# A change to a kernel

A Trainium2 kernel in Tile. Each change is traced through the code before it is run; then its result is given, and at the end why.

## The inputs

From the reference program:

~~~python
D_MODEL = 1024
BATCH = 1
SEQ = 1024
DEPTH = 2
N_MIXERS = 2
N_A_LAYERS = (DEPTH + 1) // 2
N_B_LAYERS = DEPTH // 2
CHUNK = 128
GATE_WIDTH = D_MODEL
GATE_GROUPS = 8
GATE_GROUP_DIM = GATE_WIDTH // GATE_GROUPS
WINDOW_DILATIONS = ((128, 1), (512, 4), (2048, 16))
N_DIL_GROUPS = len(WINDOW_DILATIONS)
ATT_HEADS = 8
HEAD_DIM = 64
ATT_WIDTH = ATT_HEADS * HEAD_DIM
N_BUCKETS = 32
MAX_EXACT = N_BUCKETS // 2
REL_MAX_DISTANCE = max(w for w, _ in WINDOW_DILATIONS)
D_FF = 4 * D_MODEL
EPS = 1e-6
NEG_INF = -1e30
kernel_name = "interleaved_gmlp_dilated_attention_trunk"
_drawn_inputs = setup_inputs
def setup_inputs(seed: int = 0) -> dict:
    key = jax.random.key(seed)
    ks = jax.random.split(key, 16)
    f32 = jnp.float32
    nrm = lambda k, shape, s: jax.random.normal(k, shape, f32) * s
    qkv_cols = 3 * N_DIL_GROUPS * ATT_HEADS * HEAD_DIM
    return {
        "x": jax.random.normal(ks[0], (BATCH, SEQ, D_MODEL), f32),
        "mix_norm_g": 1.0 + nrm(ks[1], (DEPTH, D_MODEL), 0.05),
        "mlp_norm_g": 1.0 + nrm(ks[2], (DEPTH, D_MODEL), 0.05),
        "final_norm_g": 1.0 + nrm(ks[3], (D_MODEL,), 0.05),
        "a_w_in": nrm(ks[4], (N_A_LAYERS, D_MODEL, 2 * GATE_WIDTH), D_MODEL ** -0.5),
        "a_ln_g": 1.0 + nrm(ks[5], (N_A_LAYERS, GATE_WIDTH), 0.05),
        "a_ln_b": nrm(ks[6], (N_A_LAYERS, GATE_WIDTH), 0.02),
        "a_w_s": nrm(ks[7], (N_A_LAYERS, GATE_GROUPS, CHUNK, CHUNK), CHUNK ** -0.5),
        "a_b_s": 1.0 + nrm(ks[8], (N_A_LAYERS, GATE_GROUPS, CHUNK), 0.1),
        "a_w_out": nrm(ks[9], (N_A_LAYERS, GATE_WIDTH, D_MODEL), GATE_WIDTH ** -0.5),
        "b_w_qkv": nrm(ks[10], (N_B_LAYERS, D_MODEL, qkv_cols), D_MODEL ** -0.5),
        "b_w_out": nrm(ks[11], (N_B_LAYERS, ATT_WIDTH, D_MODEL), ATT_WIDTH ** -0.5),
        "rel_bias": nrm(ks[12], (N_BUCKETS, N_DIL_GROUPS * ATT_HEADS), 0.5),
        "w_up": nrm(ks[13], (DEPTH, D_MODEL, D_FF), D_MODEL ** -0.5),
        "w_down": nrm(ks[14], (DEPTH, D_FF, D_MODEL), D_FF ** -0.5),
    }
def setup_inputs(seed=0):
    import zlib
    import numpy as np
    out = dict(_drawn_inputs(seed))
    spreads = {}
    factors = {'a_ln_g': 2.7, 'a_ln_b': 6.621}
    for name, (base, spread) in spreads.items():
        noise = np.random.default_rng([zlib.crc32(name.encode()), seed]).standard_normal(out[name].shape)
        drawn = base * np.exp(spread * noise) if base else spread * noise
        out[name] = __import__('jax').numpy.asarray(drawn.astype(out[name].dtype))
    for name, factor in factors.items():
        out[name] = (out[name] * factor).astype(out[name].dtype)
    return out
~~~

## The kernel

This version passes the check below. Parts that the changes do not touch are left out, as marked.

~~~python
from contextlib import ExitStack
import numpy as np
import concourse.bass as bass
import concourse.tile as tile
from concourse import mybir
from concourse._compat import with_exitstack
from concourse.masks import make_identity
F32 = mybir.dt.float32
F32R = mybir.dt.float32r
AF = mybir.ActivationFunctionType
ALU = mybir.AluOpType
PSUM = bass.MemoryType.PSUM
DRAM = bass.MemoryType.DRAM
P = 128
D = 1024
S = 1024
HALF = 512
KT = D // P
EPS = 1e-6
NEG = 1e30
BIG = 3.0e38
DIL = (1, 4, 16)
VEC = 384
def half(s):
    return slice(s * HALF, (s + 1) * HALF)
def blk(b, n=1):
    return slice(b * P, (b + n) * P)
class Event:
    def __init__(self):
        self.t = None
class Flow:
    def __init__(self):
        self.t, self.side = 0.0, []
    def add(self, gen, after=0.0):
        self.side.append([gen, (None, self.t + after)])
    def pe(self, ns):
        self.t += ns
    def ready(self, s):
        ev, at = s[1]
        if ev is None:
            return at
        return None if ev.t is None else ev.t + at
# ... lines 43 to 48 left out
    def pump(self):
        while True:
            for s in self.side:
                at = self.ready(s)
                if at is not None and at <= self.t:
                    self.step(s)
                    break
            else:
                return
    def run(self, ns):
        self.t += ns
        self.pump()
    def until(self, there):
        while not there():
            at = [a for a in (self.ready(s) for s in self.side) if a is not None]
            self.t = max(self.t, min(at))
            self.pump()
    def drain(self):
        while self.side:
            at = [a for a in (self.ready(s) for s in self.side) if a is not None]
            self.t = max(self.t, min(at))
            self.pump()
ORDER = (1, 2, 0)
COL = 0.422
# ... lines 73 to 86 stand in the diff
    psm = ctx.enter_context(tc.tile_pool(name="psm", bufs=MMB, space=PSUM))
    psa = ctx.enter_context(tc.tile_pool(name="psa", bufs=8 - MMB, space=PSUM))
# ... lines 89 to 99 stand in the diff
        def __init__(self, t):
            self.hi, self.lo = t[:, 0, :], t[:, 1, :]
        def split(self, src):
            n = src.shape[1]
            split(self.hi[:, 0:n], self.lo[:, 0:n], src)
            return self
        def both(self):
            return self.hi, self.lo
    def pair(name="y"):
        return Pair(slot((P, 2, HALF), F32R, name))
    def wpair(name="wp"):
        return Pair(wpool.tile([P, 2, HALF], F32R, tag="w", name=name))
    def raw():
        return tpool.tile([P, HALF], F32, tag="r", name="r", bufs=4)
    def load(src, t=None):
        src, n = src if isinstance(src, list) else [src], 0
        t = raw() if t is None else t
        for x in src:
            nc.sync.dma_start(t[:, n:n + x.shape[1]], x)
            n += x.shape[1]
        return t[:, 0:n]
    def mm_bank():
        return psm.tile([P, HALF], F32, tag="mm", name="mm")
    def at_bank():
        return psa.tile([P, HALF], F32, tag="at", name="at")
# ... lines 125 to 132 left out
        flow.pe(TRANSPOSE)
    vec = const.tile([P, 7, KT], F32, name="vec")
    nc.scalar.dma_start(vec, vecs)
    ident = const.tile([P, P], F32, name="ident")
    make_identity(nc, ident)
    ones = const.tile([P, P], F32, name="ones")
    nc.vector.memset(ones, 1.0)
    scalars = small.tile([P, 2], F32, name="scalars", bufs=1)
# ... lines 141 to 147 stand in the diff
    def weight(src):
        lo = wpool.tile([P, D], F32R, tag="w", name="wlo")
        hi = wpool.tile([P, D], F32R, tag="w", name="whi")
        for i in range(2):
            split(hi[:, half(i)], lo[:, half(i)], load(src[:, half(i)]))
        return hi, lo
    def mm(bank, w, cols, x, ks=None):
        hi, lo = w
        n = len(cols)
        for k in range(n) if ks is None else ks:
            c = cols[k]
            flow.until(lambda: len(x) > k)
            matmul(bank, hi[:, c], x[k][0], start=(k == 0), stop=False)
            matmul(bank, hi[:, c], x[k][1], start=False, stop=False)
            matmul(bank, lo[:, c], x[k][0], start=False, stop=(k == n - 1))
            flow.pump()
    KCOLS = [blk(k) for k in range(KT)]
    def rsqrt(src, scale, out=None):
        n = src.shape[1]
        sd = small.tile([P, n], F32, tag="sd", name="sd")
        nc.scalar.activation(sd, src, AF.Sqrt, bias=eps, scale=scale)
        v = small.tile([P, n], F32, tag="rv", name="rv")
        nc.vector.tensor_scalar(v, src, scale, EPS, op0=ALU.mult, op1=ALU.add)
# ... lines 171 to 178 left out
    class Square:
# ... lines 180 to 182 left out
        def add(self, k):
            sq = temp()[:, 0:self.n]
            nc.scalar.activation(sq, h[k][:, self.cols], AF.Square)
            if k == 0:
                self.acc = sq
                self.parts = [sq]
            elif k < KT - 1:
                nc.gpsimd.tensor_tensor(self.acc, self.acc, sq, op=ALU.add)
            elif self.n < HALF:
                self.parts.append(sq)
            else:
                nc.vector.tensor_tensor(self.acc, self.acc, sq, op=ALU.add)
        def rms(self, out=None):
            ps = at_bank()
# ... lines 197 to 203 left out
    class Direct(Square):
# ... lines 205 to 207 left out
        def add(self, k):
            sq = temp()[:, 0:self.n]
            nc.scalar.activation(sq, h[k][:, self.cols], AF.Square)
            self.parts.append(sq)
            if k > 1:
                self.sum(k - 2)
        def sum(self, k):
            for b, ps in enumerate(self.ps):
                matmul(ps[:, 0:1], self.parts[k][:, blk(b)], ones[:, 0:1], passes=2, start=k == 0, stop=k == KT - 1)
        def rms(self, out=None):
# ... lines 218 to 229 left out
    def normed(sq, gi, out):
# ... lines 231 to 233 left out
        for k in range(KT):
            t = temp()
            nc.vector.scalar_tensor_tensor(t, h[k][:, sq.cols], vec[:, gi, k:k + 1], pb, op0=ALU.mult, op1=ALU.mult)
            hi, lo = pair().both()
# ... lines 238 to 240 left out
    def start_norm(sq, gi):
        out = []
        flow.add(normed(sq, gi, out), LAT["sum"])
        return out
    def add_h(o, cols, ps):
        x = h[o][:, cols]
        nc.vector.tensor_tensor(x, x, ps, op=ALU.add)
    LAG = 3
    def lagged(n, load, w, cols, out, ys):
        lag = len(w)
        for s in range(2):
            b = [at_bank() if s or m >= MMB else mm_bank() for m in range(lag)]
            for k in range(len(cols)):
                for m in range(lag):
                    mm(b[m], w[m], cols, ys[s], (k,))
                    if k == len(cols) - 1:
                        out(m, s, b[m])
        for m in range(lag, n):
            both(load(m), cols, ys, lambda s, b: out(m, s, b))
    def both(w, cols, ys, out):
        for s in range(2):
            b = mm_bank()
            mm(b, w, cols, ys[s])
            out(s, b)
    SEVEN = (5, 6, 1, 7, 3, 2, 4)
    def three(bank, w, c, x, start, stop, own=slice(0, HALF), **kw):
        matmul(bank, w.hi[:, c], x.hi[:, own], start=start, stop=False, **kw)
        matmul(bank, w.hi[:, c], x.lo[:, own], start=False, stop=False, **kw)
        matmul(bank, w.lo[:, c], x.hi[:, own], start=False, stop=stop, **kw)
    def product(bank, w, xs, more=False):
        for k, x in enumerate(xs):
            three(bank, w, blk(k), x, not more and k == 0, k == len(xs) - 1, skip_group_check=True)
            flow.pump()
    class Weights:
        def __init__(self, src, own=None, place=None):
            self.own, self.place = own or raw, place or wpair
            self.w = {}
            self.r = {ij: load(src(*ij), self.own()) for ij in ((1, 0), (1, 1), (0, 0), (0, 1))}
        def __getitem__(self, p):
            return self.w[p]
        def split(self, p, src):
            self.w[p] = self.place().split(src)
        def steps(self):
            r, tt = self.r, nc.gpsimd.tensor_tensor
            self.split(4, r[1, 1])
            r3 = temp()[:, 0:r[0, 0].shape[1]]
            tt(r3, r[0, 0], r[1, 0], op=ALU.subtract)
            tt(r[1, 0], r[1, 0], r[1, 1], op=ALU.add)
            tt(r[1, 1], r[1, 0], r[0, 0], op=ALU.subtract)
            yield
            self.split(1, r[0, 0])
            tt(r[0, 0], r[0, 1], r[1, 1], op=ALU.subtract)
            yield
            for p, src in ((5, r[1, 0]), (6, r[1, 1]), (7, r3), (3, r[0, 0]), (2, r[0, 1])):
                self.split(p, src)
                yield
# ... lines 297 to 308 stand in the diff
            self.t = {1: self.blocks[0, 0], 2: self.blocks[1, 0], 3: self.blocks[1, 1], 4: [], 5: [], 6: [], 7: []}
            self.kept = []
        def first(self, sq, gi):
            r = sq.rms()
            yield LAT["rms"]
            pb = spread(r)
            for k in range(KT):
                if k < 4:
                    self.kept.append(slot((P, 2, HALF), F32, "keep"))
                y = self.kept[k % 4][:, k // 4, :]
                nc.vector.scalar_tensor_tensor(y, h[k][:, sq.cols], vec[:, gi, k:k + 1], pb, op0=ALU.mult, op1=ALU.mult)
                x = pair().split(y)
                yield LAT["tile"]
                self.blocks[k // 4, 0].append(x)
        def second(self, sq, gi):
            r = sq.rms()
            yield LAT["rms"]
# ... lines 326 to 345 left out
        def rest(self):
            for k, x in enumerate(self.kept):
                t3, t4 = x[:, 0, :], x[:, 1, :]
                if k == 3:
                    t4 = temp()
                    nc.gpsimd.tensor_copy(t4, x[:, 1, :])
                self.t[7].append(pair("t3").split(t3))
                self.t[4].append(pair("t4").split(t4))
    def start_terms(sq, s, gi, terms):
        flow.add((terms.second if s else terms.first)(sq, gi), LAT["sum"])
# ... lines 356 to 361 left out
    ys = [[], []]
    sq = [Square(half(0)), Square(half(1))]
    def load_x(s, k):
        nc.sync.dma_start(h[k][:, half(s)], xT[k * P:(k + 1) * P, half(s)])
    def scaled(s, k):
        x, g = h[k][:, half(s)], vec[:, 0, k:k + 1]
        hi, lo = pair().both()
# ... lines 369 to 372 left out
        nc.vector.scalar_tensor_tensor(lo, x, g, hi.bitcast(F32), op0=ALU.mult, op1=ALU.subtract)
# ... lines 374 to 379 left out
    def gate_weights():
        for i in range(2):
# ... lines 382 to 390 left out
            ps = at_bank()
# ... lines 392 to 398 left out
    def spatial():
        for n in range(8):
# ... lines 401 to 409 left out
            for i in range(2):
                t, hi, lo = temp(), rtemp(), rtemp()
# ... lines 412 to 416 left out
            for i in range(2):
                hi, lo = parts[i]
                ps = at_bank()
# ... lines 420 to 438 left out
    for gi, chunks in enumerate(((0, 1, 2), (3, 4, 5), (6, 7))):
        banks = {}
        for k in range(KT):
# ... lines 442 to 460 left out
            order = [(e, i, n, f) for i, n in enumerate(chunks) for f in range(2) for e in range(3)]
# ... lines 462 to 482 left out
    def u_split(s):
        out = []
        for m in range(8):
            hi, lo = pair().both()
# ... lines 487 to 491 left out
    for tiles in ((0, 1, 2), (3,), (4,), (5, 6, 7)):
        w = [weight(w_u[m]) for m in tiles]
        for s in range(2):
            for i, m in enumerate(tiles):
                b = mm_bank()
                mm(b, w[i], KCOLS, ys[s])
                flow.until(lambda: gated[4 * s + 3].t is not None)
                u_out(m, s, b)
            if tiles[-1] == 7:
                us.append(u_split(s))
    sq = [Square(half(0)), Square(half(1))]
    terms = Terms()
    for tiles in ((0, 1), (2,), (3,), (4, 5, 6, 7)):
        w = [weight(w_o[m]) for m in tiles]
        for s in range(2):
            for i, m in enumerate(tiles):
                b = mm_bank()
                mm(b, w[i], KCOLS, us[s])
                add_h(m, half(s), b)
                sq[s].add(m)
# ... lines 512 to 518 stand in the diff
            hidden[k, what] = dram.tile([P, HALF], F32, tag=f"hid{k}_{what}", name=f"hid{k}_{what}", bufs=1)
        return hidden[k, what]
    def kept(k, terms):
        for what, t in terms.items():
            nc.sync.dma_start(hidden_tile(k, what), t)
    def squared(t, src=None):
        nc.scalar.activation(t, t if src is None else src, AF.Relu)
        nc.scalar.activation(t, t, AF.Square)
    def hidden_terms(q, c11, c21, c12, c22, t2, store=True):
        t3 = spare()
        nc.vector.tensor_tensor(t3, c22, c12, op=ALU.subtract)
        nc.vector.tensor_tensor(c12, c12, c11, op=ALU.subtract)
        if store:
            kept(q, {1: c11, 3: c22, 7: t3, 5: c12})
        nc.vector.tensor_tensor(t2, c22, c12, op=ALU.subtract)
        t4 = spare()
        nc.vector.tensor_tensor(t4, c21, t2, op=ALU.subtract)
        if store:
            kept(q, {2: c21, 6: t2, 4: t4})
# ... lines 538 to 557 stand in the diff
                    squared(c[q, i, s], b)
                if s and i:
                    hidden_terms(q, c[q, 0, 0], c[q, 1, 0], c[q, 0, 1], c[q, 1, 1], c[q, 0, 0])
            if s == 0:
                w = up_weights(2)
                for _ in w.steps():
                    pass
        x.rest()
        for q in range(2, 16):
            down = Down(layer) if q == 15 else None
            wn = down.weights(0) if down else up_weights(q + 1)
            more = ahead(wn)
            more()
            d = at_bank()
            product(d, w[5], x.t[5])
            more()
            c22 = temp()
            nc.scalar.activation(c22, d, AF.Copy)
# ... lines 576 to 621 left out
    class Down:
# ... lines 623 to 640 left out
        def early(self, which):
            src = {}
            for n, p in enumerate(which):
                if n % 2 == 0:
                    two = slot((P, 2, HALF), F32, "hr")
# ... lines 646 to 651 left out
        def run(self, w):
            for t, (a, ks) in enumerate(self.todo):
                hs = {(i, s): h[a + 4 * i][:, half(s)] for i in range(2) for s in range(2)}
                wn = None
                if t < 17:
                    wn = self.weights(t + 1, **(dict(own=temp, place=pair) if t == 16 else {}))
                more = ahead(wn)
                more()
                def xs(p):
                    return [self.x[self.order[k]][p] for k in ks]
                def add(i, s, src, engine=nc.vector):
                    engine.tensor_tensor(hs[i, s], hs[i, s], src, op=ALU.add)
# ... lines 664 to 715 left out
        def close(self, last):
            for cols, after in last:
                s, n = cols.start // HALF, cols.stop - cols.start
                own = slice(cols.start - s * HALF, cols.stop - s * HALF)
                sq = (Direct if n < HALF and cols.stop == S else Square)(cols)
                for o in range(8):
                    b = mm_bank()
                    for j in range(2):
                        three(b[:, 0:n], self.we[o % 4], blk(2 * (o // 4) + j), self.xe[j, s], j == 0, j == 1, own)
                        flow.pump()
                    with tc.high_priority(offset=PRIO if isinstance(sq, Direct) else 0):
                        add_h(o, cols, b[:, 0:n])
                        sq.add(o)
                after(sq)
    tab = small.tile([33, 24], F32, name="tab", bufs=1)
    nc.vector.memset(tab[32:33, :], NEG)
    nc.scalar.dma_start(tab[0:32, :], rel)
    bvec = dram.tile([8, 3, VEC], F32, name="bvec", bufs=1)
    def bias_rows():
        for g in range(3):
            oh = temp()
            nc.scalar.dma_start(oh[0:33, 0:VEC], onehot[:, g, :])
            yield 12000
            ps = at_bank()
            matmul(ps[0:8, 0:VEC], tab[:, 8 * g:8 * g + 8], oh[0:33, 0:VEC], passes=4, start=True, stop=True)
            bv = temp()
# ... lines 742 to 754 stand in the diff
        w = 2 * P if g < 2 else P
        if g < 2:
            nc.sync.dma_start(rev.rearrange("p (a b) -> p a b", a=2),
                              bass.AP(tensor=bvec.tensor, offset=off, ap=[[1, P], [3 * VEC, 2], [1, 2 * P]]))
        else:
            nc.vector.memset(rev[:, 0:2 * P], NEG)
            for r in range(2):
                nc.sync.dma_start(
                    rev[64 * r:64 * r + 64, 0:2 * P].rearrange("p (a b) -> p a b", a=2)[:, :, 64 - 64 * r:128 - 64 * r],
                    bass.AP(tensor=bvec.tensor, offset=off + 64, ap=[[1, 64], [3 * VEC, 2], [1, 64]]))
        t = spare().rearrange("p (a b) -> p a b", a=2)
        src = rev[:, 0:2 * w]
        nc.vector.tensor_copy(t[:, :, 0:w], bass.AP(tensor=src.tensor, offset=src.offset + w - 1,
                                                    ap=[list(src.ap[0]), [w, 2], [-1, w]]))
        return t
    def permuted(t, s, g):
        d = DIL[g]
        if g == 0:
            return t[:, half(s)]
        n = HALF // d
# ... lines 775 to 799 stand in the diff
        for b in range(4):
            transpose(pt[:, blk(b)], src[:, blk(b)])
        p4 = pt.rearrange("p (b a c) -> p b a c", b=4, a=2)
        hi, lo = u.V[part][:, :, 0:4:3, :], u.V[part][:, :, 1:3, :]
        with tc.high_priority(offset=PRIO):
# ... lines 805 to 858 stand in the diff
        elif g == 1:
            keys = [(2 * j, 1), (2 * j, 2)]
        else:
            keys = [(2 * j - 1, 2) if j else (0, 1), (2 * j, 2)]
        at = [0, keys[0][1] * P]
        return keys, at, at[1] + keys[1][1] * P
    def scores(u, j):
        keys, at, width = geometry(u.g, j)
        sb = [at_bank(), at_bank()]
        for i in range(2):
            kc = blk(*keys[i])
            c = slice(at[i], at[i] + keys[i][1] * P)
            for a, b in ((0, 0), (0, 1), (1, 0)):
                for hd in range(2):
                    r = slice(64 * hd, 64 * hd + 64)
                    matmul(sb[hd][:, c], u.q[a][r, blk(2 * j + i)], u.k[b][r, kc],
                           start=(a == 0 and b == 0), stop=(a == 1))
        ps = []
        for hd in range(2):
            p = temp()
            for i in range(2):
# ... lines 880 to 883 left out
                nc.vector.tensor_tensor_reduce(out=p[:, c], in0=sb[hd][:, c], in1=bt, op0=ALU.add, op1=ALU.min,
                                               scale=1.0, scalar=BIG, accum_out=m)
# ... lines 886 to 888 left out
    def turned(u, j, ps, last=False):
        _, _, width = geometry(u.g, j)
# ... lines 891 to 900 left out
    def values(u, j, pts):
        keys, at, _ = geometry(u.g, j)
# ... lines 903 to 906 left out
        pv = at_bank()
        for hd in range(2):
            lst = list(parts.items())
            for n, (kb, cs) in enumerate(lst):
                pc, oc, w = cs[0][0], hd * 2 * P + cs[0][1], len(cs) * P
                tv, at_ = place(u.g, kb)
                va = u.V[tv][:, at_, 2 * hd:2 * hd + 2, :]
                for e in range(2):
                    matmul(pv[:, oc:oc + w], va, pts[hd][e][:, pc:pc + w], start=(hd == 0 and n == 0 and e == 0),
                           stop=(n == len(lst) - 1 and e == 1), skip_group_check=True)
        for hd in range(2):
            r, x = slice(64 * hd, 64 * hd + 64), slice(64 - 64 * hd, 128 - 64 * hd)
            o, c = u.N[r, 2 * j * P:(2 * j + 2) * P], slice(hd * 2 * P, (hd + 1) * 2 * P)
            nc.scalar.activation(o, pv[x, c], AF.Copy)
            nc.vector.tensor_tensor(o, o, pv[r, c], op=ALU.add)
    half_done = Event()
    def attention():
        seq = [(i, j) for i in range(NU) for j in range(4)]
        done = {}
        def begin(n):
# ... lines 927 to 932 stand in the diff
                flow.add(merge(u.hp, j // 2), LAT["soft"])
            if j == 3:
                u.scored.t = flow.t
                if u.g:
                    exchange(u)
            return flow.t
        yield U[0].qk, LAT["qk"]
        ts = begin(0)
        for n, (i, j) in enumerate(seq[:-4]):
            u = U[i]
            yield max(0.0, ts + LAT["soft"] - flow.t)
            ts = None
            pts = turned(u, j, done.pop(n))
            if n + 1 < len(seq):
                nu = U[seq[n + 1][0]]
                if nu.qk.t is not None and nu.qk.t + LAT["qk"] <= flow.t:
                    ts = begin(n + 1)
            yield LAT["turn"]
            yield u.v, 0
            if j == 0:
                if u.hp > 0:
                    yield merged[u.hp - 1, 1], 0
                u.N = slot(name="N")
            values(u, j, pts)
            if j == 3:
                u.pv.t = flow.t
            if u.g == 0 and j % 2:
                valued[u.hp, j // 2].t = flow.t
            if ts is None:
                yield nu.qk, LAT["qk"]
# ... lines 963 to 972 stand in the diff
            valued[u.hp, x].t = flow.t
        yield 600
        at[1] = begin(n0 + 1)
        for j in range(4):
            yield max(0.0, at[j] + LAT["soft"] - flow.t)
            yield half_done, 0
            pts[j] = turned(u, j, done.pop(n0 + j), True)
            if j < 2:
                at[j + 2] = begin(n0 + j + 2)
            if j % 2:
                flow.add(pair(j // 2), LAT["turn"] - 1000)
    ex = {}
    def exchange(u):
        g = u.g
        sc = dram.tile([S, 4], F32, tag=f"sc{g}", name=f"sc{g}")
        if g == 1:
            dst = sc.rearrange("(n q r) v -> q r n v", n=2, r=4)
            nc.sync.dma_start(dst, u.st.rearrange("p (r n) a b -> p r n (a b)", n=2))
        else:
            dst = sc.rearrange("(q b r) v -> r q b v", b=8, r=2)
# ... lines 993 to 998 left out
    def merge(hp, i):
# ... lines 1000 to 1022 left out
        def factors(g):
            fe = temp()
# ... lines 1025 to 1033 left out
        rest = None
        fe_ns = LAT["fe"] * (1.0 if hp == 3 else LAT["fex"])
        for g in (1, 2):
            fe = factors(g)
            yield fe_ns
            pb = spread_factors(fe)
            t = temp()
            nc.vector.tensor_tensor(own(t, g), permuted(us_[g].N, i, g), own(pb, g), op=ALU.mult)
            if rest is None:
                rest = t
            else:
                nc.vector.tensor_tensor(rest, rest, t, op=ALU.add)
        fe = factors(0)
        yield fe_ns
        yield valued[hp, i], 0
        N = us_[0].N[:, half(i)]
        pb = spread_factors(fe)
        with tc.high_priority(offset=PRIO):
# ... lines 1052 to 1071 stand in the diff
        if hp not in wbo:
            wbo[hp] = weight(w_bo[hp])
    def proj_mm(hp, i, m, b, start, stop):
        proj_load(hp)
        w, x = wbo[hp], outs[hp, i]
# ... lines 1077 to 1119 stand in the diff
        for k in {0: (1, 3, 5), 512: (0, 4), 768: (0,)}[sq.cols.start]:
            far[k] = temp().rearrange("p (k t) -> p k t", k=n)
            for i in range(n):
                nc.scalar.activation(far[k][:, i, :], h[k + i][:, sq.cols], AF.Copy, scale=vec[:, 4, k + i:k + i + 1])
        r = sq.rms()
        yield LAT["rms"]
        pb = spread(r)
        out = outT.rearrange("(k p) t -> p k t", p=P)
        pc = spare()[:, 0:sq.n] if far else None
        if far:
            nc.scalar.activation(pc, pb[:, 0:sq.n], AF.Copy)
        for k in range(0, KT, n):
            t = far[k] if k in far else temp().rearrange("p (k t) -> p k t", k=n)
            for i in range(n):
                if k in far:
                    nc.gpsimd.tensor_tensor(t[:, i, :], t[:, i, :], pc, op=ALU.mult)
                else:
                    nc.vector.scalar_tensor_tensor(t[:, i, :], h[k + i][:, sq.cols], vec[:, 4, k + i:k + i + 1],
                                                   pb[:, 0:sq.n], op0=ALU.mult, op1=ALU.mult)
# ... lines 1139 to 1161 left out
def kernel(**inputs):
# ... lines 1163 to 1167 left out
    qkv = a["b_w_qkv"][0].reshape(D, 3, 3, 4, P).transpose(0, 3, 2, 1, 4).reshape(D, 36 * P)
    up = a["w_up"].reshape(2, 2, 4, P, 2, 16, P).transpose(0, 5, 4, 1, 3, 2, 6).reshape(2, 16, 2, 2, P, HALF)
    dn = a["w_down"].reshape(2, 2, 16, P, 2, 4, P).transpose(0, 5, 4, 1, 3, 2, 6)
    arrays = {
        "xT": a["x"][0].T,
        "w_u": _stationary(w_in[:, :D]),
        "w_v": w_in[:, D:].reshape(KT, P, D),
        "w_o": _stationary(a["a_w_out"][0]),
        "w_s": a["a_w_s"][0].transpose(2, 0, 1),
        "b_s": a["a_b_s"][0].reshape(1, D),
        "w_qkv": _stationary(qkv),
        "w_bo": a["b_w_out"][0].reshape(4, P, D),
        "rel": a["rel_bias"],
        "w_up": up,
        "w_dn": dn[..., 0:15, :].reshape(2, 4, 2, 2, P, 15 * P),
        "w_dl": dn[..., 15, :].transpose(0, 1, 4, 2, 3, 5).reshape(2, 4, P, HALF),
        "vecs": np.stack([col(a["mix_norm_g"][0]), col(a["mlp_norm_g"][0]), col(a["mix_norm_g"][1]),
                          col(a["mlp_norm_g"][1]), col(a["final_norm_g"]), col(a["a_ln_g"][0]),
# ... lines 1186 to 1192 stand in the diff
        maps[f"in_{name}"] = v
        args.append(nc.dram_tensor(f"in_{name}", v.shape, mybir.dt.from_np(v.dtype), kind="ExternalInput").ap())
    args.append(nc.dram_tensor("outT", (D, S), F32, kind="ExternalOutput").ap())
    with tile.TileContext(nc) as tc:
        trunk(tc, *args)
    r = run_bass_kernel_spmd(nc, [maps], core_ids=[0])
    return np.ascontiguousarray(r.results[0]["outT"].T).reshape(1, S, D)
~~~

## The check

Each version is built for the chip and then run in the instruction-level simulator with its race detector on. The run must end, and the outputs must be finite and agree with the reference within bounds. A version can fail by a data race, a semaphore race, a deadlock, NaN or inf, wrong values, a read of memory that it has not written, or a refusal by the build. The simulator fills memory that was never written with NaN and refuses most reads of bytes that still belong to an earlier tile. Tile gives a tile its slot at its first write; tiles of one tag take their slots in the order in which the code first writes them, while other ready work may be reordered; a deadlock over slots is found when the kernel is built. The race detector takes semaphore waits and drains, with what follows from them, as order. Queue order serves between TensorE's matmuls and transposes, except in the row-tile case below; on another engine it does not order a compute instruction's write after an earlier compute instruction's read, whatever the distance. It also counts as data races, when nothing orders them, two engines on one PSUM bank and 32-partition quadrant, reads included; two matmuls from different row tiles of one tiling mode into one bank and quadrant; and two Pool instructions in which different Q7 cores both read or both write the same 16 partitions, the cores being counted from each operand's start partition. A wait on an engine's compute instruction covers its earlier compute instructions. Most reads of SBUF or PSUM bytes last written under another tensor's name are refused, padding included.

## Change 1, to the kernel above

~~~diff
--- before.py
+++ after.py
@@ -73,14 +73,15 @@
 TRANSPOSE = 115.0
 PRIO = 60
 MMB = 3
-LAT = dict(sum=2600.0, rms=2600.0, tile=1600.0, gate=8500.0, soft=4200.0, turn=3800.0, fe=1300.0, v=2000.0, qk=2700.0, merge=2600.0, out=700.0, fex=3.0, ve=1600.0)
+NT = 11
+LAT = dict(sum=2600.0, rms=2600.0, tile=1600.0, gate=8500.0, soft=4200.0, turn=3800.0, fe=1300.0, v=2000.0, qk=2700.0, merge=2600.0, out=700.0, fex=3.0, ve=1600.0, load=3000.0)
 @with_exitstack
 def trunk(ctx: ExitStack, tc: tile.TileContext, xT, w_u, w_v, w_o, w_s, b_s, w_qkv, w_bo, rel,
           w_up, w_dn, w_dl, vecs, onehot, outT):
     nc = tc.nc
     flow = Flow()
     const = ctx.enter_context(tc.tile_pool(name="const", bufs=1))
-    slots = ctx.enter_context(tc.tile_pool(name="slots", bufs=28))
+    slots = ctx.enter_context(tc.tile_pool(name="slots", bufs=38))
     wpool = ctx.enter_context(tc.tile_pool(name="wpool", bufs=8))
     tpool = ctx.enter_context(tc.tile_pool(name="tpool", bufs=8))
     small = ctx.enter_context(tc.tile_pool(name="small", bufs=4))
@@ -89,11 +90,11 @@
     dram = ctx.enter_context(tc.tile_pool(name="dram", bufs=2, space=DRAM))
     ctx.enter_context(tc.manual_schedule(engines={mybir.EngineType.PE}))
     def temp():
-        return tpool.tile([P, HALF], F32, tag="t", name="t")
+        return tpool.tile([P, HALF], F32, tag="t", name="t", bufs=NT)
     def spare():
         return tpool.tile([P, HALF], F32, tag="b", name="b", bufs=2)
     def rtemp():
-        return tpool.tile([P, HALF], F32R, tag="t", name="tr")
+        return tpool.tile([P, HALF], F32R, tag="t", name="tr", bufs=NT)
     def slot(shape=(P, S), dtype=F32, name="s"):
         return slots.tile(list(shape), dtype, tag="s", name=name)
     class Pair:
@@ -141,7 +142,7 @@
     eps, warm = scalars[:, 0:1], scalars[:, 1:2]
     nc.vector.memset(eps, EPS)
     nc.scalar.activation(warm, eps, AF.Copy)
-    h = [const.tile([P, S], F32, name=f"h{k}") for k in range(KT)]
+    h = [slot(name=f"h{k}") for k in range(KT)]
     def split(hi, lo, src):
         nc.scalar.activation(hi, src, AF.Copy)
         nc.vector.tensor_tensor(lo, src, hi.bitcast(F32), op=ALU.subtract)
@@ -297,12 +298,22 @@
     def ahead(w):
         it = w.steps() if w else iter(())
         return lambda: next(it, None)
-    def plain(layer, q):
+    def plain(src):
         w = {}
         for j in range(2):
             for i in range(2):
-                w[i, j] = wpair().split(load(w_up[layer, q, i, j]))
+                w[i, j] = wpair().split(load(src(i, j)))
         return w
+    def up(layer, q):
+        return lambda i, j: w_up[layer, q, i, j]
+    def classical(x, first, s, banks):
+        order = [(j, k) for j in range(2) for k in range(4)] if s == 0 else [(j, k) for k in range(4) for j in range(2)]
+        for n, (j, k) in enumerate(order):
+            xs = x.blocks[j, s]
+            flow.until(lambda: len(xs) > k)
+            for t, b in enumerate(banks):
+                three(b, first[t // 2][t % 2, j], blk(k), xs[k], n == 0, n == 7)
+                flow.pump()
     class Terms:
         def __init__(self):
             self.blocks = {(j, s): [] for j in range(2) for s in range(2)}
@@ -512,7 +523,7 @@
             if tiles[-1] == 7:
                 start_terms(sq[s], s, 1, terms)
                 if s == 0:
-                    first = [plain(0, q) for q in range(2)]
+                    first = [plain(up(0, q)) for q in range(2)]
     hidden = {}
     def hidden_tile(k, what):
         if (k, what) not in hidden:
@@ -538,20 +549,14 @@
         return {1: c11, 3: c22, 7: t3, 5: c12, 2: c21, 6: t2, 4: t4}
     def mlp(layer, x, first, last):
         def up_weights(q):
-            return Weights(lambda i, j: w_up[layer, q, i, j])
+            return Weights(up(layer, q))
         tiles = [(q, i) for q in range(2) for i in range(2)]
         c = {}
         for s in range(2):
             banks = [at_bank() if (n < 2) == (s == 1) else mm_bank() for n in range(4)]
             if s == 0:
                 banks = [mm_bank() if n < 3 else at_bank() for n in range(4)]
-            order = [(j, k) for j in range(2) for k in range(4)] if s == 0 else [(j, k) for k in range(4) for j in range(2)]
-            for n, (j, k) in enumerate(order):
-                xs = x.blocks[j, s]
-                flow.until(lambda: len(xs) > k)
-                for b, (q, i) in zip(banks, tiles):
-                    three(b, first[q][i, j], blk(k), xs[k], n == 0, n == 7)
-                    flow.pump()
+            classical(x, first, s, banks)
             for b, (q, i) in zip(banks, tiles):
                 c[q, i, s] = temp()
                 with tc.high_priority(offset=PRIO):
@@ -742,13 +747,20 @@
             nc.vector.tensor_copy(bv[0:8, 0:VEC], ps[0:8, 0:VEC])
             nc.sync.dma_start(bvec[:, g, :], bv[0:8, 0:VEC])
     flow.add(bias_rows())
-    nxt, firsts = [], []
+    units = [(hp, g) for hp in range(4) for g in ORDER]
+    NU = len(units)
+    def qkv(*tiles):
+        at = [3 * (units[i][0] * 3 + units[i][1]) + m for i, m in tiles]
+        return lambda i, j: w_qkv[at[i]][:, half(j)]
+    xa = Terms()
+    firsts = []
     def begin_attention(sq):
-        if not nxt:
-            firsts.extend(weight(w_qkv[3 * ORDER[0] + m]) for m in range(LAG))
-        nxt.append(start_norm(sq, 2))
+        if not firsts:
+            firsts.extend(plain(qkv(*t)) for t in (((0, 0), (0, 1)), ((0, 2), (1, 2))))
+            start_terms(sq, 0, 2, xa)
+        else:
+            start_terms(sq, 1, 2, xa)
     mlp(0, terms, first, [(half(s), begin_attention) for s in range(2)])
-    ys = nxt
     def bias_tile(hp, g):
         off = bvec.offset + (2 * hp * 3 + g) * VEC
         rev = temp()
@@ -775,25 +787,28 @@
         return t.rearrange("p (r q) -> p q r", r=d)[:, s * n:(s + 1) * n, :]
     def own(t, g):
         return t if g == 0 else t.rearrange("p (q r) -> p q r", r=DIL[g])
-    units = [(hp, g) for hp in range(4) for g in ORDER]
-    NU = len(units)
     class Unit:
         pass
     U = []
     for hp, g in units:
         u = Unit()
         u.hp, u.g = hp, g
-        u.qk, u.scored, u.v_first, u.v, u.pv = Event(), Event(), Event(), Event(), Event()
+        u.qk, u.scored, u.v, u.pv = Event(), Event(), Event(), Event()
+        u.V, u.left, u.vt, u.tiles, u.out = None, 2, {}, {}, 0
         U.append(u)
     merged = {(hp, i): Event() for hp in range(4) for i in range(2)}
     valued = {(hp, i): Event() for hp in range(4) for i in range(2)}
-    projected = {(hp, i): Event() for hp in range(4) for i in range(2)}
     def place(g, kb):
         return (kb % 2, kb // 2) if g == 1 else (kb // 4, kb % 4)
-    def v_side(i, src, part):
+    def v_side(i, src, part, kept):
         u = U[i]
         if i > 0:
             yield U[i - 1].pv, 0
+        if kept:
+            t = temp()
+            nc.sync.dma_start(t, src)
+            src = t
+            yield LAT["load"]
         if u.V is None:
             u.V = [slot((P, 4, 4, 64), F32R, "V") for _ in range(2)]
         pt = at_bank()
@@ -805,54 +820,95 @@
             nc.scalar.activation(hi, p4, AF.Copy)
             nc.vector.tensor_tensor(lo, p4, hi.bitcast(F32), op=ALU.subtract)
         u.left -= 1
-        first = u.left == 1
         yield LAT["v"]
-        (u.v_first if first else u.v).t = flow.t
-    def unit_qkv(i):
+        if u.left == 0 and u.v.t is None:
+            u.v.t = flow.t
+    def put(dst, a, b):
+        if b is None:
+            nc.scalar.activation(dst, a, AF.Copy)
+        else:
+            nc.vector.tensor_tensor(dst, a, b, op=ALU.add)
+    def out_v(i, s, a, b, kept):
         u = U[i]
-        g = u.g
-        u.V, u.left = None, 2
-        u.bias = bias_tile(u.hp, g)
-        load = lambda m: weight(w_qkv[3 * (u.hp * 3 + g) + m])
-        qk, vt = {}, {}
-        def out(m, s, ps):
-            src = own(ps, g)
-            if i == NU - 1 and m == 2 and s == 0:
-                half_done.t = flow.t
-            if m == 2:
-                if g < 2:
-                    t = temp()
-                    dst = t if g == 0 else t.rearrange("p (r q) -> p q r", r=4)
-                    with tc.high_priority(offset=PRIO):
-                        nc.scalar.activation(dst, src, AF.Copy)
-                    flow.add(v_side(i, t, s), LAT["ve"])
-                else:
-                    for e in range(2):
-                        if s == 0:
-                            vt[e] = temp()
-                        nc.scalar.activation(vt[e].rearrange("p (r q) -> p q r", r=8)[:, 32 * s:32 * s + 32, :],
-                                             src[:, :, 8 * e:8 * e + 8], AF.Copy)
-                        if s == 1:
-                            flow.add(v_side(i, vt[e], e), LAT["ve"])
-                return
-            if s == 0:
-                if m == 1 and i > 0:
-                    flow.until(lambda: U[i - 1].scored.t is not None)
-                qk[m] = [slot((P, S), F32R, f"{'qk'[m]}{e}") for e in range(2)]
-            hi, lo = qk[m]
-            hi, lo = permuted(hi, s, g), permuted(lo, s, g)
-            sc = -0.125 if m == 0 else 1.0
-            with tc.high_priority(offset=PRIO):
-                nc.scalar.activation(hi, src, AF.Copy, scale=sc)
-                nc.vector.scalar_tensor_tensor(lo, src, sc, hi.bitcast(F32), op0=ALU.mult, op1=ALU.subtract)
-            if m == 1 and s == 1:
-                u.q, u.k = qk[0], qk[1]
-                u.qk.t = flow.t
-        if i == 0:
-            lagged(3, load, firsts, KCOLS, out, ys)
+        ready = []
+        with tc.high_priority(offset=PRIO):
+            if u.g < 2:
+                t = temp()
+                put(t if u.g == 0 else t.rearrange("p (r q) -> p q r", r=4), own(a, u.g),
+                    None if b is None else own(b, u.g))
+                ready.append((s, t))
+            else:
+                for e in range(2):
+                    if e not in u.vt:
+                        u.vt[e] = temp()
+                    c = slice(8 * e, 8 * e + 8)
+                    put(u.vt[e].rearrange("p (r q) -> p q r", r=8)[:, 32 * s:32 * s + 32, :], own(a, 2)[:, :, c],
+                        None if b is None else own(b, 2)[:, :, c])
+                u.out += 1
+                if u.out == 2:
+                    ready = [(e, u.vt.pop(e)) for e in range(2)]
+        for part, t in ready:
+            if kept:
+                d = dram.tile([P, HALF], F32, tag=f"v{i}_{part}", name=f"v{i}_{part}", bufs=1)
+                nc.sync.dma_start(d, t)
+                t = d
+            flow.add(v_side(i, t, part, kept), LAT["ve"])
+    def out_qk(i, m, s, a, b, over):
+        u = U[i]
+        if m not in u.tiles:
+            u.tiles[m] = [slot((P, S), F32R, f"{'qk'[m]}{e}") for e in range(2)]
+        hi, lo = (permuted(t, s, u.g) for t in u.tiles[m])
+        sc = -0.125 if m == 0 else 1.0
+        with tc.high_priority(offset=PRIO):
+            if b is not None:
+                t = a if over else temp()
+                nc.vector.tensor_tensor(t, a, b, op=ALU.add)
+                a = t
+            a = own(a, u.g)
+            nc.scalar.activation(hi, a, AF.Copy, scale=sc)
+            nc.vector.scalar_tensor_tensor(lo, a, sc, hi.bitcast(F32), op0=ALU.mult, op1=ALU.subtract)
+        u.out_qk = getattr(u, "out_qk", 0) + 1
+        if u.out_qk == 4:
+            u.q, u.k = u.tiles[0], u.tiles[1]
+            u.qk.t = flow.t
+    def out(tile, s, a, b=None, over=False):
+        i, m = tile
+        if m == 2:
+            out_v(i, s, a, b, i % 2 == 1)
         else:
-            for m in range(3):
-                both(load(m), KCOLS, ys, lambda s, b: out(m, s, b))
+            out_qk(i, m, s, a, b, over)
+    def seven(w, x, more, ready, put_out):
+        a = mm_bank()
+        product(a, w[1], x.t[1])
+        more()
+        u = temp()
+        with tc.high_priority(offset=PRIO):
+            nc.scalar.activation(u, a, AF.Copy)
+        b = mm_bank()
+        product(b, w[6], x.t[6])
+        more()
+        with tc.high_priority(offset=PRIO):
+            nc.vector.tensor_tensor(u, u, b, op=ALU.add)
+        d = mm_bank()
+        product(d, w[5], x.t[5])
+        more()
+        c22 = temp()
+        with tc.high_priority(offset=PRIO):
+            nc.vector.tensor_tensor(c22, u, d, op=ALU.add)
+        e = mm_bank()
+        product(e, w[7], x.t[7])
+        more()
+        ready()
+        put_out(1, 1, c22, e, True)
+        product(d, w[3], x.t[3], True)
+        more()
+        put_out(0, 1, u, d)
+        product(a, w[2], x.t[2], True)
+        more()
+        put_out(0, 0, a)
+        product(e, w[4], x.t[4], True)
+        more()
+        put_out(1, 0, u, e, True)
     def geometry(g, j):
         if g == 2:
             keys = [(2 * j, 1), (2 * j + 1, 1)]
@@ -927,6 +983,7 @@
             i, j = seq[n]
             u = U[i]
             if j == 0:
+                u.bias = bias_tile(u.hp, u.g)
                 u.st = small.tile([P, 8, 2, 2], F32, tag=f"st{u.g}", name=f"st{u.g}", bufs=2)
             done[n] = scores(u, j)
             if u.g == 0 and j % 2:
@@ -963,10 +1020,8 @@
                 ts = begin(n + 1)
         u, n0, pts, at = U[-1], len(seq) - 4, {}, {0: ts}
         def pair(x):
-            yield (u.v if x else u.v_first), 0
+            yield u.v, 0
             if x == 0:
-                for s in range(2):
-                    split_N(2, s)
                 u.N = slot(name="N")
             for j in (2 * x, 2 * x + 1):
                 values(u, j, pts[j])
@@ -1052,20 +1107,18 @@
             nc.vector.tensor_tensor(N, N, pb, op=ALU.mult)
             nc.vector.tensor_tensor(N, N, rest, op=ALU.add)
         yield LAT["sum"]
-        if hp != 2:
-            if hp < 3:
-                if (hp, i) != (0, 0):
-                    yield projected[hp + i - 1, 1 - i], 0
-                split_N(hp, i)
-                flow.add(project_side(hp, i), 1600)
-            else:
-                split_N(hp, i)
+        if hp < 3:
+            if i == 0:
+                kept_N[hp] = dram.tile([P, S], F32, tag=f"N{hp}", name=f"N{hp}", bufs=1)
+            nc.sync.dma_start(kept_N[hp][:, half(i)], N)
+        else:
+            split_N(hp, i, N)
         merged[hp, i].t = flow.t
     outs = {}
-    def split_N(hp, i):
+    kept_N = {}
+    def split_N(hp, i, N):
         hi, lo = pair("o").both()
-        N = [u for u in U if u.hp == hp and u.g == 0][0].N
-        split(hi, lo, N[:, half(i)])
+        split(hi, lo, N)
         outs[hp, i] = (hi, lo)
     wbo = {}
     def proj_load(hp):
@@ -1077,43 +1130,91 @@
         matmul(b, w[0][:, blk(m)], x[0], start=start, stop=False)
         matmul(b, w[0][:, blk(m)], x[1], start=False, stop=False)
         matmul(b, w[1][:, blk(m)], x[0], start=False, stop=stop)
-    def project_side(hp, i):
+    def project_three(i, m, b, start, stop):
+        for hp in range(3):
+            proj_mm(hp, i, m, b, start and hp == 0, stop and hp == 2)
+            flow.pump()
+    three_done = Event()
+    def ahead_of_last():
+        for hp in range(3):
+            N = slot(name="N")
+            nc.sync.dma_start(N, kept_N[hp])
+            for i in range(2):
+                split_N(hp, i, N[:, half(i)])
+        for hp in range(3):
+            proj_load(hp)
+        yield 4000
         for m in range(8):
             b = mm_bank()
-            proj_mm(hp, i, m, b, True, True)
-            add_h(m, half(i), b)
-            yield 900
-        projected[hp, i].t = flow.t
-        if i == 1:
-            del wbo[hp]
-    for i in range(NU):
-        if i == 0:
-            flow.add(attention())
-        unit_qkv(i)
+            for hp in range(3):
+                proj_mm(hp, 0, m, b, hp == 0, hp == 2)
+            add_h(m, half(0), b)
+            yield 0
+        three_done.t = flow.t
+    quads = []
+    for i in range(1, NU):
+        quads.append(((i, 0), (i, 1)))
+        if i % 2 == 0:
+            quads.append(((i, 2), (i + 1, 2)))
+    flow.add(attention())
+    for s in range(2):
+        banks = [at_bank() if (n < 2) == (s == 1) else mm_bank() for n in range(4)]
+        if s == 0:
+            banks = [mm_bank() if n < 3 else at_bank() for n in range(4)]
+        classical(xa, firsts, s, banks)
+        for b, tile in zip(banks, ((0, 0), (0, 1), (0, 2), (1, 2))):
+            out(tile, s, b)
+        if s == 0:
+            w = Weights(qkv(*quads[0]))
+            for _ in w.steps():
+                pass
+    xa.rest()
+    hd = [dram.tile([P, S], F32, tag=f"hd{k}", name=f"hd{k}", bufs=1) for k in range(KT)]
+    for k in range(KT):
+        nc.sync.dma_start(hd[k], h[k])
+    for n, two in enumerate(quads):
+        wn = Weights(qkv(*quads[n + 1])) if n + 1 < len(quads) else None
+        more = ahead(wn)
+        more()
+        def ready():
+            i, m = two[0]
+            if m < 2:
+                flow.until(lambda: U[i - 1].scored.t is not None)
+        seven(w, xa, more, ready, lambda i, *x: out(two[i], *x))
+        w = wn
+    half_done.t = flow.t
+    for k in range(KT):
+        h[k] = slot(name=f"h{k}")
+        nc.sync.dma_start(h[k], hd[k])
+    flow.until(lambda: merged[2, 1].t is not None)
+    flow.add(ahead_of_last())
     sq = [Square(half(0)), Square(half(1))]
     terms = Terms()
     for i in range(2):
-        flow.until(lambda: (2, i) in outs)
-        banks = [mm_bank() for _ in range(MMB)]
-        for m in range(MMB):
-            proj_mm(2, i, m, banks[m], True, False)
-            flow.pump()
+        banks = []
         if i == 0:
-            first = [plain(1, 0)]
+            flow.until(lambda: three_done.t is not None)
+        else:
+            banks = [mm_bank() for _ in range(MMB)]
+            for m in range(MMB):
+                project_three(i, m, banks[m], True, False)
+        if i == 0:
+            first = [plain(up(1, 0))]
         proj_load(3)
         flow.until(lambda: (3, i) in outs)
         for m in range(8):
-            if m < MMB:
+            if m < len(banks):
                 b = banks[m]
             else:
                 b = mm_bank()
-                proj_mm(2, i, m, b, True, False)
-            proj_mm(3, i, m, b, False, True)
+                if i == 1:
+                    project_three(i, m, b, True, False)
+            proj_mm(3, i, m, b, i == 0, True)
             add_h(m, half(i), b)
             sq[i].add(m)
             flow.pump()
         start_terms(sq[i], i, 3, terms)
-    first.append(plain(1, 1))
+    first.append(plain(up(1, 1)))
     quarter = lambda i: slice(i * 256, (i + 1) * 256)
     def final(sq):
         n, far = HALF // sq.n, {}
@@ -1186,7 +1287,7 @@
                           col(a["a_ln_b"][0])], axis=1),
         "onehot": _onehot(),
     }
-    nc = bacc.Bacc("TRN2", target_bir_lowering=False, num_devices=1)
+    nc = bacc.Bacc("TRN2", target_bir_lowering=False, num_devices=1, dynamic_dma_scratch_size=1024)
     maps, args = {}, []
     for name, v in arrays.items():
         v = np.ascontiguousarray(v)
~~~

### Trace

**1. The hunks in order.**
- Pools: `NT = 11`, so tag "t" goes from 8 to 11 buffers. Tag "s" goes from 28 to 38. `LAT` gains `load`.
- `h` moves from `const` to tag "s".
- `plain` takes a source function. `up` and `classical` are factored out.
- `begin_attention` loads `firsts` as two `plain` calls (tag "w") and starts `Terms` `xa`.
- `v_side` may reload from DRAM. `out_v`, `out_qk`, `out` and `seven` replace `unit_qkv`.
- `u.bias` moves into `begin`.
- `merge` stores N in DRAM (`kept_N`). `project_side` goes, with its `del wbo[hp]`.
- `project_three` and `ahead_of_last` come in. `h` is spilled to `hd` and reloaded.
- The last projection loop is rewritten.
- `Bacc` gets `dynamic_dma_scratch_size=1024`.

**2. SBUF space.** Before:
- slots 28 × 4096 = 114688
- "w" 8 × 4096 = 32768
- "t" 8 × 2048 = 16384
- "r" 8192, "b" 4096, `h` 32768
- sum 208896 bytes, 204 KiB

After:
- slots 38 × 4096 = 155648
- "w" 32768, "t" 11 × 2048 = 22528, "r" 8192, "b" 4096
- sum 223232 bytes, 218 KiB

The Trainium skill's SBUF page gives 224 KiB active, less a 16 KiB descriptor carveout. If the argument shrinks that carveout to 1 KiB, 223 KiB remain. The small tiles of `const` and `small` then have 5 KiB where they had 4 KiB. Printed DMAs issue from sync and scalar, whose descriptors do not use that SBUF ring. No overflow appears.

**3. Slots of tag "s" with `h` inside.** In the first MLP the seven terms hold 7 × 4 = 28 pairs, and `h` adds 8: 36 of 38.

Around `classical(xa, ...)` the writes are `h` 8, `kept` 4, the first half's pairs 8, the second half's about 16, q and k of unit 0 another 4, and its V 2. That is 42. Can the last four get room? The final reads of the old `h` are those of `second` and `nc.sync.dma_start(hd[k], h[k])`. The spill takes no slot and depends only on finished values, so early `h` tiles can go before the last pairs are written. No cycle shows there; lines 326 to 345 are unseen.

**4. Slots in the quads.** A middle unit has 28 term pairs, q and k 4, V 2, and at most 3 N tiles for one `hp`, which makes 37. `ready` holds the next q and k until `U[i - 1].scored`. `yield U[i - 1].pv, 0` holds the next V, and `yield merged[u.hp - 1, 1], 0` the next N. The count stays under 38.

**5. PSUM in `seven`.** Tag "mm" has 3 banks. `a`, `b` and `d` take them. `e` needs a fourth allocation, but `b` ends at `tensor_tensor(u, u, b, ...)`, before `product(e, ...)`. `a`, `d` and `e` then remain open. Each is read before its second product only through added semaphores, and VectorE takes one PSUM input per instruction: `u` and `c22` are SBUF. For `a`, the copy into `u` precedes `product(a, w[2], x.t[2], True)`, and with `more` true that product has no `start`, so it accumulates as intended. Legal.

**6. `kept_N` and `hd`.** Each half of `kept_N[hp]` is written in `merge`. The load in `ahead_of_last` follows `flow.until(lambda: merged[2, 1].t is not None)`, so both halves were written under that name. `hd[k]` is written whole from `h[k]` and read back whole. These accesses are tracked as tile dependencies.

**7. Tag "w" in the quads.** The current weights hold 7 tiles. The first `more()` adds the next p = 4, giving 8. Each later `more()` follows a product whose weight has just ended, for example `product(a, w[1], x.t[1])`. Eight suffice.

**8. Tag "w" after the quads.** Is the removal of `del wbo[hp]` harmless? `weight` writes `wlo` and `whi`, two tiles of tag "w". `ahead_of_last` runs `for hp in range(3): proj_load(hp)`, which is 6 tiles. They serve `proj_mm(hp, 0, ...)` there, and then stay in `wbo` for `project_three(1, ...)`.

The main loop at i = 0 first waits for `three_done`, so those six are written earlier in code order. Then comes `first = [plain(up(1, 0))]`: j and i each run over two values, and each trip is one `wpair`, so 4 more tiles of tag "w". Then `proj_load(3)` adds 2.

| tiles, in write order | last reader |
|---|---|
| 1–6: `wbo[0..2]` | `project_three` at i = 1 |
| 7–10: `first` | `classical` in the second MLP |
| 11–12: `wbo[3]` | `proj_mm(3, 1, ...)` |

The pool has `bufs=8`. The quads' weights are finished by then and do not hold slots for ever, but even an empty pool admits only tiles 1 to 8.

**9. Can tile 9 ever get a slot?** Tiles 1 to 6 free after the TensorE work of `project_three(1, m, ...)`. Tiles 7 and 8 free in the second MLP. TensorE follows code order, because of `tc.manual_schedule(engines={mybir.EngineType.PE})`. Before any `project_three(1, ...)` stand the eight calls `proj_mm(3, 0, m, b, True, True)` of i = 0, which read `w[0][:, blk(m)]` of `wbo[3]`, tiles 11 and 12.

Tiles of one tag are first written in code order, so 11 waits for 9, and 9 waits for a release. That release waits on TensorE behind the reads of 11 and 12. The circle closes.

Could an earlier load of `wbo[3]` break it? The printed callers of `proj_load` are `ahead_of_last` with `range(3)`, `proj_mm`, and this loop. Lines 1000 to 1022 of `merge` are unseen. Even if `wbo[3]` came early, 8 tiles would be held by `wbo` and `first` would wait without blocking; no printed line does that.

The old count confirms the limit. `project_side` made the last reads of `wbo[0]` and `wbo[1]` ahead of the last loop, so `wbo[2]` 2 + `first` 4 + `wbo[3]` 2 = 8 exactly. The new total is 12.

**10. Tag "t" with 11 buffers.** Four `pts`, two `p`, up to two waiting V inputs, `u`, `c22` and `r3` make 11, and the temporaries of `merge` come on top. Whether they coincide depends on the pumped times and on left-out lines. This is a possible second slot cycle of the same kind, not needed for the finding.

**11. Weighing.** Step 9's cycle does not depend on timing: 12 tiles must be held in 8 slots, and the TensorE order fixes the wait. Space, PSUM and the DRAM spills show no earlier fault. The temporaries of step 10 would only add the same class. The forecast is a slot deadlock found when the kernel is built, at the loads of `first` and `wbo[3]`.

Verdict before the run: it deadlocks (chance of passing: 4 in 100).

### Result

The version deadlocked.

~~~text
DeadlockException: Deadlock detected!
Tile wp_14469 (needed by I-14472, InstActivation from kernel.py::147) is waiting for a slot of tag 'w' of pool 'wpool' (bufs=8); all of that tag's slots are held by whi_14072, whi_14082, whi_14092, wlo_14071, wlo_14081, wlo_14091, wp_14459, wp_14464.
Tile r_14803 (needed by I-14804, InstDMACopy from kernel.py::119) is waiting for a slot of tag 'r' (without tag= or offset=, a tile's tag is its name) of pool 'tpool' (bufs=4); all of that tag's slots are held by r_14470, r_14475, r_14481, r_14485.
If the tiles on a line above must be live at the same time, raise bufs= for their tag or give some of them another tag.
  line 1297, in kernel: with tile.TileContext(nc) as tc:
~~~

## Trying a fix

Steps 8 and 9 found this. The held `whi`/`wlo` tiles are `wbo[0..2]`; `wp_14459` and `wp_14464` open `first`, and `wp_14469` is tile 9. Loading `first` after both projection halves leaves exactly 8 tiles, keeping the stored N and single load of `wbo`.

~~~diff
--- before.py
+++ after.py
@@ -1199,6 +1199,4 @@
             for m in range(MMB):
                 project_three(i, m, banks[m], True, False)
-        if i == 0:
-            first = [plain(up(1, 0))]
         proj_load(3)
         flow.until(lambda: (3, i) in outs)
@@ -1215,5 +1213,5 @@
             flow.pump()
         start_terms(sq[i], i, 3, terms)
-    first.append(plain(up(1, 1)))
+    first = [plain(up(1, q)) for q in range(2)]
     quarter = lambda i: slice(i * 256, (i + 1) * 256)
     def final(sq):
~~~

Tag "w" then sees 6 tiles of `wbo[0..2]` and 2 of `wbo[3]`, which fill `bufs=8`. The 8 tiles of `first` wait only for projections that need none of them, and the four "r" buffers follow. SBUF totals stay the same. The second MLP, with `h` in tag "s", was not scheduled to its end, and no values were compared, so a hidden slot cycle or race remains possible. Chance of passing: 72 in 100.

The patched version passed the check.

The pass confirms that loading `first` after both halves removes the circle in tag "w", and shows no second slot cycle, race or wrong value; the patched version was not run on a chip. It cures the fault and keeps the rest of the change. It gives up the early load of `plain(up(1, 0))` at `i == 0`. Placing those pairs in tag "s" is another place to mend, untested.

## Why change 1 failed

The deciding rule is stated with the check: tiles of one tag are first written in the order in which the code writes them. A release therefore never comes when it stands on in-order TensorE behind a reader of a tile whose own slot waits, directly or through the tiles before it in that order, for the same release.

Before the change, `project_side` applied `wbo[0]` and `wbo[1]` to both halves ahead of the last loop, so their slots were free when `first` was loaded.

On a chip. The build stops while the instructions are being ordered, so no program exists and nothing reaches a chip.

The trace in hindsight. The forecast was right, and steps 8 and 9 decided it.

The sums of step 2 recount to 208896 and 223232 bytes.

Step 3 rested on the left-out lines of `second`, and step 10 on pumped times and left-out lines. The patched version keeps `NT = 11` and 38 slots, so the slot doubts of steps 3, 4 and 10 produce no deadlock in that build. Its build also settles the space sum of step 2. Step 9's aside on an early `wbo[3]` was not run.

To carry over. When a change makes preloaded weights live until a later loop trip, count all tiles of their tag in first-write order up to the first release, and check whether that release stands on an in-order engine behind a reader of a tile still waiting for a slot.
